# A change to a kernel

A Trainium2 kernel in Tile. Each change is traced through the code before it is run; then its result is given, and at the end why.

## The inputs

From the reference program:

~~~python
D_MODEL = 1024
BATCH = 1
SEQ = 1024
DEPTH = 2
A_HEADS = 4
A_KEY_DIM = 128
A_VAL_DIM = 128
A_KEY_WIDTH = A_HEADS * A_KEY_DIM
A_WIDTH = A_HEADS * A_VAL_DIM
HGRN_CHUNK = 64
B_WIDTH = D_MODEL - A_WIDTH
B_BLOCKS = 8
B_BLOCK_DIM = B_WIDTH // B_BLOCKS
B_CONV = 4
RG_C = 8.0
C_HEADS = 16
C_HEAD_DIM = D_MODEL // C_HEADS
Q_BLOCK = 128
D_FF = 2816
FFN_CONV = 3
EPS = 1e-6
N_EVEN = (DEPTH + 1) // 2
N_ODD = DEPTH // 2
EVEN_SIZES = (A_KEY_WIDTH, A_KEY_WIDTH, A_WIDTH, A_WIDTH, B_WIDTH, B_WIDTH)
EVEN_IN = sum(EVEN_SIZES)
ODD_SIZES = (D_MODEL, D_MODEL, D_MODEL, C_HEADS)
ODD_IN = sum(ODD_SIZES)
kernel_name = 'hybrid_hgrn2_rglru_fox_convffn'
_drawn_inputs = setup_inputs
def setup_inputs(seed: int = 0) -> dict:
    key = jax.random.key(seed)
    ks = jax.random.split(key, 20)
    f32 = jnp.float32
    nrm = jax.random.normal
    a0 = jax.random.uniform(ks[11], (N_EVEN, B_WIDTH), f32, 0.9 ** (1.0 / RG_C), 0.999 ** (1.0 / RG_C))
    return {
        'x': nrm(ks[0], (BATCH, SEQ, D_MODEL), f32),
        'norm_gains': 1.0 + 0.1 * nrm(ks[1], (DEPTH, 4, D_MODEL), f32),
        'even_w_in': nrm(ks[2], (N_EVEN, D_MODEL, EVEN_IN), f32) * D_MODEL ** -0.5,
        'hgrn_lb_logits': 0.1 * nrm(ks[3], (DEPTH + 1, A_KEY_WIDTH), f32),
        'hgrn_norm': 1.0 + 0.1 * nrm(ks[4], (N_EVEN, A_WIDTH), f32),
        'rg_conv_w': nrm(ks[5], (N_EVEN, B_CONV, B_WIDTH), f32) * B_CONV ** -0.5,
        'rg_conv_b': 0.01 * nrm(ks[6], (N_EVEN, B_WIDTH), f32),
        'rg_wa': nrm(ks[7], (N_EVEN, B_BLOCKS, B_BLOCK_DIM, B_BLOCK_DIM), f32) * B_BLOCK_DIM ** -0.5,
        'rg_ba': 0.01 * nrm(ks[8], (N_EVEN, B_WIDTH), f32),
        'rg_wx': nrm(ks[9], (N_EVEN, B_BLOCKS, B_BLOCK_DIM, B_BLOCK_DIM), f32) * B_BLOCK_DIM ** -0.5,
        'rg_bx': 0.01 * nrm(ks[10], (N_EVEN, B_WIDTH), f32),
        'rg_lambda': jnp.log(a0) - jnp.log1p(-a0),
        'even_w_out': nrm(ks[12], (N_EVEN, A_WIDTH + B_WIDTH, D_MODEL), f32) * (A_WIDTH + B_WIDTH) ** -0.5,
        'odd_w_in': nrm(ks[13], (N_ODD, D_MODEL, ODD_IN), f32) * D_MODEL ** -0.5,
        'fox_f_bias': jax.random.uniform(ks[14], (N_ODD, C_HEADS), f32, 1.0, 5.0),
        'odd_w_out': nrm(ks[15], (N_ODD, D_MODEL, D_MODEL), f32) * D_MODEL ** -0.5,
        'ffn_w_up': nrm(ks[16], (DEPTH, D_MODEL, 2 * D_FF), f32) * D_MODEL ** -0.5,
        'ffn_conv_w': nrm(ks[17], (DEPTH, FFN_CONV, 2 * D_FF), f32) * FFN_CONV ** -0.5,
        'ffn_conv_b': 0.01 * nrm(ks[18], (DEPTH, 2 * D_FF), f32),
        'ffn_w_down': nrm(ks[19], (DEPTH, D_FF, D_MODEL), f32) * D_FF ** -0.5,
    }
def setup_inputs(seed=0):
    import zlib
    import numpy as np
    out = dict(_drawn_inputs(seed))
    spreads = {}
    factors = {'hgrn_lb_logits': 8.0, 'rg_ba': 34.946, 'rg_bx': 25.755, 'ffn_conv_b': 4.76}
    for name, (base, spread) in spreads.items():
        noise = np.random.default_rng([zlib.crc32(name.encode()), seed]).standard_normal(out[name].shape)
        drawn = base * np.exp(spread * noise) if base else spread * noise
        out[name] = __import__('jax').numpy.asarray(drawn.astype(out[name].dtype))
    for name, factor in factors.items():
        out[name] = (out[name] * factor).astype(out[name].dtype)
    return out
~~~

## The kernel

This version passes the check below. Parts that the changes do not touch are left out, as marked.

~~~python
from contextlib import ExitStack
import concourse.bass as bass
import concourse.tile as tile
from concourse import mybir
from concourse.masks import make_identity
from concourse._compat import with_exitstack
F32 = mybir.dt.float32
F32R = mybir.dt.float32r
I32 = mybir.dt.int32
U8 = mybir.dt.uint8
AF = mybir.ActivationFunctionType
ALU = mybir.AluOpType
AX = mybir.AxisListType
PSUM = bass.MemoryType.PSUM
DRAM = bass.MemoryType.DRAM
P = 128
D = 1024
T = 1024
KT = D // P
HT = 512
NH = T // HT
# ... lines 22 to 39 left out
    rg_bx: bass.AP,
    rg_lambda: bass.AP,
    even_w_out: bass.AP,
    odd_w_in: bass.AP,
    fox_f_bias: bass.AP,
    odd_w_out: bass.AP,
    ffn_w_up: bass.AP,
    ffn_conv_w: bass.AP,
    ffn_conv_b: bass.AP,
    ffn_w_down: bass.AP,
    out: bass.AP,
):
    nc = tc.nc
    act, dve, pe, pool = nc.scalar, nc.vector, nc.tensor, nc.gpsimd
    const = ctx.enter_context(tc.tile_pool(name="const", bufs=1))
    dram = ctx.enter_context(tc.tile_pool(name="dram", bufs=1, space=DRAM))
    hpool = ctx.enter_context(tc.tile_pool(name="hpool", bufs=4))
    rawp = ctx.enter_context(tc.tile_pool(name="rawp", bufs=3))
# ... lines 58 to 65 stand in the diff
        return psp.tile([P, 4, P], F32, tag="tr", name="tr")
    def scoped(name, bufs, space=None):
        kw = {} if space is None else {"space": space}
        return tc.tile_pool(name=name, bufs=bufs, reuse_waits="tile", **kw)
    x_rows = [x[0, t * P : (t + 1) * P, :] for t in range(8)]
    out_rows = [out[0, t * P : (t + 1) * P, :] for t in range(8)]
    mids = [
        [dram.tile([P, D], F32, tag=f"mid{i}_{t}", name=f"mid{i}_{t}") for t in range(8)]
        for i in range(3)
    ]
    ident = const.tile([P, P], F32, name="ident")
    make_identity(nc, ident)
    def rsqrt(v, n, tagp):
        y = small.tile([P, n], F32, tag=f"ry{n}", name=f"ry_{tagp}")
        c = small.tile([P, n], F32, tag=f"rc{n}", name=f"rc_{tagp}")
        dve.tensor_scalar(
            out=y.bitcast(I32), in0=v.bitcast(I32), scalar1=-0.5, scalar2=float(0x5F3759DF),
            op0=ALU.mult, op1=ALU.add,
        )
        for _ in range(3):
            dve.tensor_tensor(out=c, in0=y, in1=y, op=ALU.mult)
            dve.scalar_tensor_tensor(out=c, in0=c, scalar=-0.5, in1=v, op0=ALU.mult, op1=ALU.mult)
            dve.scalar_tensor_tensor(out=y, in0=c, scalar=1.5, in1=y, op0=ALU.add, op1=ALU.mult)
        return y
    def log1p_into(o, e, tmp, tmp2):
        dve.tensor_scalar(out=tmp, in0=e, scalar1=2.0, scalar2=None, op0=ALU.add)
        dve.reciprocal(out=tmp, in_=tmp)
        dve.tensor_tensor(out=tmp, in0=tmp, in1=e, op=ALU.mult)
        dve.tensor_tensor(out=tmp2, in0=tmp, in1=tmp, op=ALU.mult)
        dve.tensor_scalar(out=o, in0=tmp2, scalar1=1.0 / 15.0, scalar2=None, op0=ALU.mult)
# ... lines 96 to 109 stand in the diff
        dve.tensor_tensor(out=lo, in0=src, in1=hi.bitcast(F32), op=ALU.subtract)
    def mm3(o, wh, wl, xh, xl, start, stop):
# ... lines 112 to 125 stand in the diff
            for i in range(NH)
        ]
    def gain_bcast(pl, l, i, which):
        g = pl.tile([P, D], F32, tag=which, name=f"gain{l}{i}")
        nc.gpsimd.dma_start(out=g, in_=norm_gains[l, i].partition_broadcast(P))
        return g
    def moments(n, parts):
        ss = small.tile([P, n], F32, tag=f"m{n}", name="ss")
        srcs = parts if isinstance(parts, list) else [parts]
        if len(srcs) == 2:
            dve.tensor_tensor(out=ss, in0=srcs[0], in1=srcs[1], op=ALU.add)
            dve.tensor_scalar(out=ss, in0=ss, scalar1=1.0 / D, scalar2=EPS, op0=ALU.mult, op1=ALU.add)
        else:
            dve.tensor_scalar(out=ss, in0=srcs[0], scalar1=1.0 / D, scalar2=EPS, op0=ALU.mult, op1=ALU.add)
        return rsqrt(ss, n, "m")
    def pre_norm(ts, xts, g, h, slot):
        n = len(ts)
        ss = small.tile([P, n], F32, tag=f"ss{n}", name="ss")
        hts = []
        for i in range(n):
            ht = slot("ht")
            act.activation(out=ht, in_=xts[i], func=AF.Square, accum_out=ss[:, i : i + 1])
            hts.append(ht)
        rs = moments(n, ss)
        for i, t in enumerate(ts):
# ... lines 151 to 154 left out
            hh, hl = h[t // 4]
            c0 = (t % 4) * P
            for q in range(2):
                tp = tr()
                for k in range(4):
                    pe.transpose(tp[:, k, :], ht[:, (4 * q + k) * P : (4 * q + k + 1) * P], ident)
                split(hh[:, 4 * q : 4 * q + 4, c0 : c0 + P], hl[:, 4 * q : 4 * q + 4, c0 : c0 + P], tp)
    def tok_proj(half, tiles, wsrc, xsrc, gpost, dst, np_, ps, slot, tail, group):
        nk = len(tiles)
        y0 = []
        ss0 = small.tile([P, 4], F32, tag="ss0", name="ss0")
        ss1 = small.tile([P, 4], F32, tag="ss1", name="ss1")
        for nh in range(2):
            acc = [ps.tile([P, HT], F32, tag="dn", name="dn", bufs=4) for _ in range(4)]
            for k in range(nk):
                w = load_split(wsrc(k, nh), 1)
                at = tiles[k]
                for tt in range(4):
                    ah = at[:, 0, tt * P : (tt + 1) * P]
                    al = at[:, 1, tt * P : (tt + 1) * P]
                    mm3(acc[tt], ah, al, w[:, 0, 0], w[:, 1, 0], k == 0, k == nk - 1)
            if nh == 0:
                for tt in range(4):
                    y = np_.tile([P, HT], F32, tag="y0", name="y0", bufs=4)
                    act.activation(out=y, in_=acc[tt], func=AF.Square, accum_out=ss0[:, tt : tt + 1])
                    dve.tensor_tensor(out=y, in0=acc[tt], in1=gpost[:, :HT], op=ALU.mult)
                    y0.append(y)
                continue
            for t0 in range(0, 4, group):
                tts = range(t0, t0 + group)
                y1s, xts = [], []
                for tt in tts:
                    y1 = slot("y1")
                    act.activation(out=y1[:, HT:], in_=acc[tt], func=AF.Square, accum_out=ss1[:, tt : tt + 1])
                    y1s.append(y1)
                rs = moments(group, [ss0[:, t0 : t0 + group], ss1[:, t0 : t0 + group]])
                for i, tt in enumerate(tts):
# ... lines 192 to 195 left out
                    dve.tensor_tensor(out=y1[:, HT:], in0=acc[tt], in1=gpost[:, HT:], op=ALU.mult)
                    for cs, src in ((slice(0, HT), y0[tt]), (slice(HT, D), y1[:, HT:])):
                        dve.scalar_tensor_tensor(
                            out=y1[:, cs], in0=src, scalar=r, in1=xt[:, cs], op0=ALU.mult, op1=ALU.add
                        )
                    nc.sync.dma_start(out=dst[t], in_=y1)
                    xts.append(y1)
# ... lines 203 to 205 left out
    def ffn(l, h, xsrc, dst, hn):
        with scoped(f"f{l}", 1) as fp, scoped(f"fps{l}", 1, PSUM) as ps:
            gpost = gain_bcast(fp, l, 3, "gpost")
            slot = lambda nm: fp.tile([P, D], F32, tag="act", name=nm, bufs=FT + 2)
# ... lines 210 to 212 left out
            for half in range(NH):
                acts = []
                for f in range(FT):
                    conv = []
                    for s in range(2):
                        c = s * FT + f
                        wt = load_cols(ffn_w_up[l], c * P)
                        u = pj()
                        proj_cols(u, wt, h, half)
                        y = fp.tile([P, HT], F32, tag=f"cv{s}", name=f"cv{s}", bufs=2 - s)
                        act.activation(
                            out=y, in_=u, func=AF.Identity, scale=cw[:, 2, c : c + 1], bias=cw[:, 3, c : c + 1]
                        )
                        for d in (1, 2):
                            wcol = cw[:, 2 - d, c : c + 1]
                            dve.scalar_tensor_tensor(
                                out=y[:, d:], in0=u[:, : HT - d], scalar=wcol, in1=y[:, d:],
                                op0=ALU.mult, op1=ALU.add,
                            )
                            if half:
                                dve.scalar_tensor_tensor(
                                    out=y[:, :d], in0=halo[:, c, 2 - d :], scalar=wcol, in1=y[:, :d],
                                    op0=ALU.mult, op1=ALU.add,
                                )
                        if not half:
                            dve.tensor_copy(halo[:, c, :], u[:, HT - 2 :])
                        conv.append(y)
# ... lines 240 to 242 left out
                    a = fp.tile([P, 2, HT], F32R, tag="act", name="act", bufs=FT + 2)
                    split(a[:, 0], a[:, 1], gt)
                    acts.append(a)
                tok_proj(
                    half, acts,
                    lambda k, nh: ffn_w_down[l, k * P : (k + 1) * P, nh * HT : (nh + 1) * HT].unsqueeze(1),
                    xsrc, gpost, dst, fp, ps, slot, tail, 2,
# ... lines 250 to 256 left out
    fb = const.tile([16, 1], F32, name="fb")
    h = new_h()
    with scoped("i0", 2) as ip:
        g = ip.tile([P, D], F32, tag="gpre", name="g00", bufs=1)
        nc.gpsimd.dma_start(out=g, in_=norm_gains[0, 0].partition_broadcast(P))
        for t0 in range(0, 8, 2):
            xts = []
            for t in (t0, t0 + 1):
                xt = ip.tile([P, D], F32, tag="xt", name="xt", bufs=8)
                nc.sync.dma_start(out=xt, in_=x_rows[t])
                xts.append(xt)
            pre_norm([t0, t0 + 1], xts, g, h, lambda nm: ip.tile([P, D], F32, tag="ht", name=nm, bufs=4))
# ... lines 269 to 283 left out
        tv = pj()[:, :P]
        pe.transpose(tv, vt, ident)
# ... lines 286 to 312 left out
        dve.reciprocal(out=mx, in_=mx)
# ... lines 314 to 332 left out
    with scoped("mix0", 1) as mp:
# ... lines 334 to 337 left out
        with scoped("t0", 1) as tp, scoped("ps0", 1, PSUM) as ps:
# ... lines 339 to 356 left out
            def block_diag(c):
                ws = []
# ... lines 359 to 369 left out
            def hgrn(hd):
                wf = load_cols(w_in, 512 + hd * P)
                keep = []
                lb_c, lbm_c = lb1[:, hd : hd + 1], lbm[:, hd : hd + 1]
                for half in range(NH):
# ... lines 375 to 385 left out
                    k1 = tmp("k1", 2)
# ... lines 387 to 400 left out
                wq = load_cols(w_in, hd * P)
# ... lines 402 to 410 left out
                wv = load_cols(w_in, 1024 + hd * P)
                vs = []
                for half in range(NH):
                    o = pj()
                    proj_cols(o, wv, h, half)
                    vT = tmp("s", 4)
# ... lines 417 to 421 left out
                    act.copy(v, t)
                    vs.append(v)
                wg = load_cols(w_in, 1536 + hd * P)
                sgs = []
                for half in range(NH):
                    o = pj()
                    proj_cols(o, wg, h, half)
                    sg = tmp("sg", 2)
                    act.activation(out=sg, in_=o, func=AF.Sigmoid)
                    sgs.append(sg)
                prev = None
                for half in range(NH):
                    fg, k1, kt = keep[half]
                    q, v, sg = qd[half], vs[half], sgs[half]
                    st = tr()
                    for i in range(4):
                        cs = slice(i * P, (i + 1) * P)
                        pe.matmul(st[:, i, :], k1[:, cs], q[:, cs], start=True, stop=True)
                    sc = scz
                    dve.copy_predicated(sc, mask, st)
                    states = []
                    ups = [ps.tile([P, 4, P], F32, tag="u", name="u", bufs=2) for _ in range(2)]
                    for n in range(8):
                        r0 = 64 * (n % 2)
                        pe.matmul(
                            ups[n % 2][:, n // 2, :], kt[r0 : r0 + 64, n // 2, :], v[r0 : r0 + 64, n // 2, :],
                            start=True, stop=True,
                        )
                    for n in range(8):
                        states.append(prev)
                        s = tp.tile([P, P], F32, tag="S", name="S", bufs=9)
                        u = ups[n % 2][:, n // 2, :]
                        if prev is None:
                            dve.tensor_copy(s, u)
                        else:
                            dve.scalar_tensor_tensor(
                                out=s, in0=prev, scalar=fg[:, 64 * n + 63 : 64 * n + 64], in1=u,
                                op0=ALU.mult, op1=ALU.add,
                            )
                        prev = s
                    om = ps.tile([P, 4, P], F32, tag="o", name="o", bufs=1)
                    for i in range(4):
                        pe.matmul(om[:, i, :], sc[:, i, :], v[:, i, :], start=True, stop=False, skip_group_check=True)
                        for e2 in range(2):
                            s = states[2 * i + e2]
                            if s is None:
                                continue
                            c0 = i * P + 64 * e2
                            pe.matmul(
                                om[64 * e2 : 64 * e2 + 64, i, :], q[:, c0 : c0 + 64], s,
                                start=False, stop=(e2 == 1), skip_group_check=True,
# ... lines 473 to 475 left out
                    ss = small.tile([P, 4], F32, tag="ss4", name="ss4")
                    dve.tensor_reduce(out=ss, in_=on, axis=AX.X, op=ALU.add)
                    dve.tensor_scalar(out=ss, in0=ss, scalar1=1.0 / P, scalar2=EPS, op0=ALU.mult, op1=ALU.add)
# ... lines 479 to 482 left out
                    oT = tr()
                    for i in range(4):
                        pe.transpose(oT[:, i, :], on[:, i, :], ident)
                    dve.scalar_tensor_tensor(
                        out=sg, in0=oT.rearrange("p a b -> p (a b)"), scalar=hg[:, hd : hd + 1], in1=sg,
# ... lines 488 to 490 left out
                    split(m[:, 0], m[:, 1], sg)
            rh = tp.tile([P, 4, 3], F32, tag="rh", name="rh")
            hs = {}
            def rg_x(c):
                wx = load_cols(w_in, 2048 + c * P)
                cc = slice(c, c + 1)
                bd = block_diag(c)
                prev = None
                for half in range(NH):
                    o = pj()
                    proj_cols(o, wx, h, half)
                    xf = tmp("xf")
                    act.activation(out=xf, in_=o, func=AF.Identity, scale=cvw[:, 3, cc], bias=cvb[:, cc])
                    for d in (1, 2, 3):
                        wcol = cvw[:, 3 - d, cc]
                        dve.scalar_tensor_tensor(
                            out=xf[:, d:], in0=o[:, : HT - d], scalar=wcol, in1=xf[:, d:],
                            op0=ALU.mult, op1=ALU.add,
                        )
                        if half:
                            dve.scalar_tensor_tensor(
                                out=xf[:, :d], in0=rh[:, c, 3 - d :], scalar=wcol, in1=xf[:, :d],
                                op0=ALU.mult, op1=ALU.add,
                            )
                    if not half:
                        dve.tensor_copy(rh[:, c, :], o[:, HT - 3 :])
                    gates = []
                    for nm, w, bias in (("a", bd[0], rba), ("x", bd[1], rbx)):
                        gp = ps.tile([P, HT], F32, tag="g", name="g", bufs=1)
                        pe.matmul(gp, w, xf, start=True, stop=True)
                        gt = tmp(f"g{nm}")
                        act.activation(out=gt, in_=gp, func=AF.Sigmoid, bias=bias[:, cc])
                        gates.append(gt)
# ... lines 524 to 526 left out
                    act.activation(out=a, in_=ra, func=AF.Exp, scale=sp8n[:, cc])
# ... lines 528 to 530 left out
                    dve.scalar_tensor_tensor(out=w, in0=w, scalar=1.0, in1=ra, op0=ALU.add, op1=ALU.mult)
                    act.activation(out=w, in_=w, func=AF.Sqrt)
                    dve.tensor_tensor(out=w, in0=w, in1=ix, op=ALU.mult)
                    hh = tmp("hs", 3)
                    dve.tensor_tensor_scan(
                        hh, a, w, 0.0 if prev is None else prev[:, HT - 1 : HT], ALU.mult, ALU.add
                    )
                    prev = hh
                    hs[c, half] = hh
            def rg_y(c):
                wy = load_cols(w_in, 2560 + c * P)
                for half in range(NH):
                    o = pj()
                    proj_cols(o, wy, h, half)
                    gy = tmp("s", 4)
                    act.activation(out=gy, in_=o, func=AF.Gelu_apprx_tanh)
                    hh = hs.pop((c, half))
                    dve.tensor_tensor(out=gy, in0=gy, in1=hh, op=ALU.mult)
                    m = mix[4 + c][half]
                    split(m[:, 0], m[:, 1], gy)
# ... lines 551 to 562 left out
        h2 = new_h()
        with scoped("n0", 1) as np_, scoped("psn0", 1, PSUM) as ps:
            gpost = gain_bcast(np_, 0, 1, "gpost")
            slot = lambda nm: np_.tile([P, D], F32, tag="sl", name=nm, bufs=8)
            ps_t = tail_to(h2, gain_bcast(np_, 0, 2, "gpre"), slot)
            for half in range(NH):
                tok_proj(
                    half, [mix[k][half] for k in range(8)],
                    lambda k, nh: even_w_out[0, k * P : (k + 1) * P, nh * HT : (nh + 1) * HT].unsqueeze(1),
                    x_rows, gpost, mids[0], np_, ps, slot, ps_t, 2,
                )
    h3 = new_h()
    ffn(0, h2, mids[0], mids[1], h3)
    w_in1 = odd_w_in[0]
    with ExitStack() as st1:
        od = [[dram.tile([P, HT], F32, tag=f"od{j}_{i}", name=f"od{j}_{i}") for i in range(NH)] for j in range(8)]
        with scoped("a1", 1) as ap, scoped("aps", 1, PSUM) as ps:
# ... lines 580 to 587 stand in the diff
            prefix = pfx.rearrange("p (a b) -> p a b", b=8)
            pool.memset(negs, 1.0)
            pool.affine_select(
                out=negs, in_=negs, pattern=[[1, P]], compare_op=ALU.is_gt, fill=0.0,
                base=0, channel_multiplier=-1,
            )
            dve.tensor_copy(cmask, negs)
            pool.memset(negs, NEG)
            pool.memset(ones, 1.0)
            pool.memset(prefix, 1.0)
            pool.affine_select(
                out=prefix, in_=prefix, pattern=[[8, 16], [1, 8]], compare_op=ALU.is_gt, fill=0.0,
                base=0, channel_multiplier=-1,
            )
            pool.affine_select(
# ... lines 603 to 771 stand in the diff
            slot = lambda nm: np_.tile([P, D], F32, tag="sl", name=nm, bufs=8)
            ps_t = tail_to(h4, gain_bcast(np_, 1, 2, "gpre"), slot)
            for half in range(NH):
                ms = []
                for j in range(8):
                    m = np_.tile([P, 2, HT], F32R, tag="m1", name="m1", bufs=14)
                    oj = rawp.tile([P, HT], F32, tag="raw", name="oj")
                    nc.sync.dma_start(out=oj, in_=od[j][half])
                    split(m[:, 0], m[:, 1], oj)
                    ms.append(m)
                tok_proj(
                    half, ms,
                    lambda k, nh: odd_w_out[0, k * P : (k + 1) * P, nh * HT : (nh + 1) * HT].unsqueeze(1),
                    mids[1], gpost, mids[2], np_, ps, slot, ps_t, 2,
                )
    ffn(1, h4, mids[2], out_rows, None)
_INS = [
# ... lines 789 to 793 left out
def kernel(**inputs):
# ... lines 795 to 797 left out
    from concourse import mybir as _mybir
    from concourse.bass_utils import run_bass_kernel_spmd as _run
    nc = _bacc.Bacc("TRN2", target_bir_lowering=False, num_devices=1)
    arrays, args = {}, []
    for name in _INS:
        a = _np.ascontiguousarray(inputs[name])
        arrays[f"in_{name}_dram"] = a
        args.append(nc.dram_tensor(f"in_{name}_dram", a.shape, _mybir.dt.from_np(a.dtype), kind="ExternalInput").ap())
    for i, (shape, dtype) in enumerate(_OUTS):
        dt = _mybir.dt.from_np(_np.dtype(dtype))
        args.append(nc.dram_tensor(f"out_{i}_dram", shape, dt, kind="ExternalOutput").ap())
# ... lines 809 to 813 left out
~~~

## The check

Each version is built for the chip and then run in the instruction-level simulator with its race detector on. The run must end, and the outputs must be finite and agree with the reference within bounds. A version can fail by a data race, a semaphore race, a deadlock, NaN or inf, wrong values, a read of memory that it has not written, or a refusal by the build. The simulator fills memory that was never written with NaN and refuses most reads of bytes that still belong to an earlier tile. Tile gives a tile its slot at its first write; tiles of one tag take their slots in the order in which the code first writes them, while other ready work may be reordered; a deadlock over slots is found when the kernel is built.

## Change 1, to the kernel above

~~~diff
--- before.py
+++ after.py
@@ -58,8 +58,7 @@
     wp = ctx.enter_context(tc.tile_pool(name="wp", bufs=4))
     small = ctx.enter_context(tc.tile_pool(name="small", bufs=3))
     psp = ctx.enter_context(tc.tile_pool(name="psp", bufs=2, space=PSUM))
-    wps = [wp]
-    turn = [0]
+    low = [False]
     def pj():
         return psp.tile([P, HT], F32, tag="pj", name="pj")
     def tr():
@@ -96,14 +95,16 @@
         for n in (13, 11, 9, 7, 5, 3):
             dve.scalar_tensor_tensor(out=o, in0=o, scalar=1.0 / n, in1=tmp2, op0=ALU.add, op1=ALU.mult)
         dve.scalar_tensor_tensor(out=o, in0=o, scalar=1.0, in1=tmp, op0=ALU.add, op1=ALU.mult)
-    def load_split(src, a):
+    def load_split(src, a, alloc=None):
         b = HT // a
         raw = rawp.tile([P, a, b], F32, tag="raw", name="raw")
         nc.sync.dma_start(out=raw, in_=src)
-        turn[0] += 1
-        hl = wps[turn[0] % len(wps)].tile([P, 2, a, b], F32R, tag="hl", name="hl")
+        if alloc is None:
+            hl = wp.tile([P, 2, a, b], F32R, tag="hl", name="hl")
+        else:
+            hl = alloc([P, 2, a, b])
         act.copy(hl[:, 0], raw)
-        dve.tensor_tensor(out=hl[:, 1], in0=raw, in1=hl[:, 0].bitcast(F32), op=ALU.subtract)
+        (pool if low[0] else dve).tensor_tensor(out=hl[:, 1], in0=raw, in1=hl[:, 0].bitcast(F32), op=ALU.subtract)
         return hl
     def split(hi, lo, src):
         act.copy(hi, src)
@@ -112,14 +113,18 @@
         pe.matmul(o, wh, xh, start=start, stop=False)
         pe.matmul(o, wh, xl, start=False, stop=False)
         pe.matmul(o, wl, xh, start=False, stop=stop)
-    def load_cols(w, c0):
+    def load_cols(w, c0, alloc=None):
         wr = w[:, c0 : c0 + P].rearrange("(k p) c -> p k c", p=P)
-        return [load_split(wr[:, 4 * i : 4 * i + 4, :], 4) for i in range(2)]
-    def proj_cols(o, wt, h, half):
+        return [load_split(wr[:, 4 * i : 4 * i + 4, :], 4, alloc) for i in range(2)]
+    def proj_steps(o, wt, h, half):
         hh, hl = h[half]
         for k in range(KT):
             w = wt[k // 4]
             mm3(o, w[:, 0, k % 4], w[:, 1, k % 4], hh[:, k, :], hl[:, k, :], k == 0, k == KT - 1)
+            yield
+    def proj_cols(o, wt, h, half):
+        for _ in proj_steps(o, wt, h, half):
+            pass
     def new_h():
         return [
             tuple(hpool.tile([P, KT, HT], F32R, tag="hT", name=f"h{s}{i}") for s in "hl")
@@ -580,8 +585,8 @@
             qa = dram.tile([16, 4, T], F32R, tag="qa", name="qa")
             ka = dram.tile([16, 4, T], F32R, tag="ka", name="ka")
             zd = dram.tile([16, T], F32, tag="zd", name="zd")
-            segs = ap.tile([P, 8, P], F32, tag="pt", name="segs", bufs=4)
-            crs = ap.tile([P, 5, P], F32R, tag="pt", name="crs", bufs=4)
+            segs = ap.tile([P, 8, P], F32, tag="pt", name="segs", bufs=3)
+            crs = ap.tile([P, 5, P], F32R, tag="pt", name="crs", bufs=3)
             cmask = ap.tile([P, P], U8, tag="cmask", name="cmask")
             negs = ap.tile([P, P], F32, tag="negs", name="negs")
             z, e, s1, s2, ls, ones, pfx, c = (segs[:, i, :] for i in range(8))
@@ -603,169 +608,273 @@
                 out=prefix, in_=prefix, pattern=[[-8, 16], [0, 8]], compare_op=ALU.is_ge, fill=0.0,
                 base=0, channel_multiplier=1,
             )
-            wf = wp.tile([P, KT, P], F32R, tag="hl", name="wf")
-            wr = rawp.tile([P, KT, 16], F32, tag="raw", name="wfr")
-            nc.sync.dma_start(out=wr, in_=w_in1[:, 3072:3088].rearrange("(k p) c -> p k c", p=P))
-            pool.memset(wf.bitcast(F32), 0.0)
-            split(wf[:, :, 0:16], wf[:, :, 32:48], wr)
-            for half in range(NH):
-                o = pj()
-                hh, hl = h3[half]
-                for k in range(KT):
-                    pe.matmul(o, wf[:, k, :], hh[:, k, :], start=(k == 0), stop=False)
-                    pe.matmul(o, wf[:, k, :], hl[:, k, :], start=False, stop=(k == KT - 1))
-                zt = ap.tile([16, HT], F32, tag="p", name="zt", bufs=2)
-                act.copy(zt, o[32:48, :])
-                dve.scalar_tensor_tensor(out=zt, in0=o[0:16, :], scalar=fb, in1=zt, op0=ALU.add, op1=ALU.add)
-                nc.sync.dma_start(out=zd[:, half * HT : (half + 1) * HT], in_=zt)
-            nc.sync.dma_start(out=z, in_=zd.rearrange("h (s c) -> (h s) c", c=P))
-            dve.scalar_tensor_tensor(out=e, in0=z, scalar=-1.0, in1=z, op0=ALU.mult, op1=ALU.min)
-            act.activation(out=e, in_=e, func=AF.Exp)
-            log1p_into(ls, e, s1, s2)
-            dve.tensor_scalar(out=z, in0=z, scalar1=0.0, scalar2=None, op0=ALU.min)
-            dve.scalar_tensor_tensor(out=ls, in0=ls, scalar=-2.0, in1=z, op0=ALU.mult, op1=ALU.add)
-            dve.tensor_tensor_scan(s1, ones, ls, 0.0, ALU.mult, ALU.add)
-            off = pj()
-            pe.matmul(off[:, 0:2], pfx, s1[:, P - 2 : P], start=True, stop=True)
-            offs = small.tile([P, 1], F32, tag="offs", name="offs", bufs=1)
-            dve.tensor_copy(offs, off[:, 1:2])
-            for n, (sign, dst, r0) in enumerate(((1.0, qa, 2), (-1.0, ka, 0))):
-                dve.tensor_scalar(out=c, in0=s1, scalar1=offs, scalar2=sign, op0=ALU.add, op1=ALU.mult)
-                split(crs[:, 2 * n], crs[:, 2 * n + 1], c)
-                for i in range(2):
-                    nc.gpsimd.dma_start(
-                        out=dst[:, r0 + i, :].rearrange("h (s c) -> h s c", c=P), in_=crs[:, 2 * n + i, :]
-                    )
-            onr = crs[:, 4, :]
-            dve.tensor_copy(onr, ones)
-            for dst, r0 in ((qa, 0), (ka, 2)):
-                for i in range(2):
-                    nc.gpsimd.dma_start(
-                        out=dst[:, r0 + i, :].rearrange("h (s c) -> h s c", c=P), in_=onr
-                    )
-            def project(j):
-                wq = load_cols(w_in1, j * P)
-                q1 = [ap.tile([P, T], F32R, tag="q1", name="q1", bufs=4) for _ in range(2)]
-                q2 = [ap.tile([P, T], F32R, tag="q2", name="q2", bufs=4) for _ in range(2)]
-                for i in range(2):
-                    nc.gpsimd.dma_start(out=q2[i][64:68, :], in_=qa[2 * j + i])
+            def small_tile(tag, n, bufs, dt=F32):
+                return ap.tile([P, n], dt, tag=tag, name=tag, bufs=bufs)
+            def forget_gates():
+                wf = wp.tile([P, KT, P], F32R, tag="hl", name="wf")
+                wr = rawp.tile([P, KT, 16], F32, tag="raw", name="wfr")
+                nc.sync.dma_start(out=wr, in_=w_in1[:, 3072:3088].rearrange("(k p) c -> p k c", p=P))
+                pool.memset(wf.bitcast(F32), 0.0)
+                split(wf[:, :, 0:16], wf[:, :, 32:48], wr)
                 for half in range(NH):
                     o = pj()
-                    proj_cols(o, wq, h3, half)
-                    cs = slice(half * HT, (half + 1) * HT)
+                    hh, hl = h3[half]
+                    for k in range(KT):
+                        pe.matmul(o, wf[:, k, :], hh[:, k, :], start=(k == 0), stop=False)
+                        pe.matmul(o, wf[:, k, :], hl[:, k, :], start=False, stop=(k == KT - 1))
+                    zt = ap.tile([16, HT], F32, tag="vT", name="zt", bufs=1)
+                    act.copy(zt, o[32:48, :])
+                    dve.scalar_tensor_tensor(out=zt, in0=o[0:16, :], scalar=fb, in1=zt, op0=ALU.add, op1=ALU.add)
+                    nc.sync.dma_start(out=zd[:, half * HT : (half + 1) * HT], in_=zt)
+                nc.sync.dma_start(out=z, in_=zd.rearrange("h (s c) -> (h s) c", c=P))
+                dve.scalar_tensor_tensor(out=e, in0=z, scalar=-1.0, in1=z, op0=ALU.mult, op1=ALU.min)
+                act.activation(out=e, in_=e, func=AF.Exp)
+                log1p_into(ls, e, s1, s2)
+                dve.tensor_scalar(out=z, in0=z, scalar1=0.0, scalar2=None, op0=ALU.min)
+                dve.scalar_tensor_tensor(out=ls, in0=ls, scalar=-2.0, in1=z, op0=ALU.mult, op1=ALU.add)
+                dve.tensor_tensor_scan(s1, ones, ls, 0.0, ALU.mult, ALU.add)
+                onr = crs[:, 4, :]
+                dve.tensor_copy(onr, ones)
+                for dst, r0 in ((qa, 0), (ka, 2)):
                     for i in range(2):
-                        mine = slice(64 * i, 64 * i + 64)
-                        oth = slice(64 - 64 * i, 128 - 64 * i)
-                        act.mul(q1[i][mine, cs], o[mine, :], 0.125)
-                        act.mul(q1[i][oth, cs], o[mine, :], 0.125)
-                        dve.scalar_tensor_tensor(
-                            out=q2[i][0:64, cs], in0=o[mine, :], scalar=0.125,
-                            in1=q1[i][mine, cs].bitcast(F32), op0=ALU.mult, op1=ALU.subtract,
+                        nc.gpsimd.dma_start(out=dst[:, r0 + i, :].rearrange("h (s c) -> h s c", c=P), in_=onr)
+            def forget_gates2():
+                off = pj()
+                pe.matmul(off[:, 0:2], pfx, s1[:, P - 2 : P], start=True, stop=True)
+                offs = small.tile([P, 1], F32, tag="offs", name="offs", bufs=1)
+                dve.tensor_copy(offs, off[:, 1:2])
+                for n, (sign, dst, r0) in enumerate(((1.0, qa, 2), (-1.0, ka, 0))):
+                    dve.tensor_scalar(out=c, in0=s1, scalar1=offs, scalar2=sign, op0=ALU.add, op1=ALU.mult)
+                    split(crs[:, 2 * n], crs[:, 2 * n + 1], c)
+                    for i in range(2):
+                        nc.gpsimd.dma_start(
+                            out=dst[:, r0 + i, :].rearrange("h (s c) -> h s c", c=P), in_=crs[:, 2 * n + i, :]
                         )
-                wk = load_cols(w_in1, D + j * P)
-                k1 = [ap.tile([P, T], F32R, tag="k1", name="k1", bufs=4) for _ in range(2)]
-                k2 = [ap.tile([P, T], F32R, tag="k2", name="k2", bufs=4) for _ in range(2)]
+            proj = {}
+            later = []
+            MINE = [slice(0, 64), slice(64, 128)]
+            def evac_q(j, half, o):
+                cs = slice(half * HT, (half + 1) * HT)
+                q1, q2 = proj[j]["q"]
                 for i in range(2):
-                    nc.gpsimd.dma_start(out=k2[i][64:68, :], in_=ka[2 * j + i])
-                for half in range(NH):
-                    o = pj()
-                    proj_cols(o, wk, h3, half)
-                    cs = slice(half * HT, (half + 1) * HT)
-                    for i in range(2):
-                        mine = slice(64 * i, 64 * i + 64)
-                        oth = slice(64 - 64 * i, 128 - 64 * i)
-                        act.copy(k1[i][mine, cs], o[mine, :])
-                        dve.tensor_tensor(
-                            out=k1[i][oth, cs], in0=o[mine, :], in1=k1[i][mine, cs].bitcast(F32), op=ALU.subtract
-                        )
-                        act.copy(k2[i][0:64, cs], o[mine, :])
-                wv = load_cols(w_in1, 2 * D + j * P)
-                vs = [ap.tile([P, 8, P], F32R, tag="v", name="v", bufs=4) for _ in range(2)]
-                for half in range(NH):
-                    o = pj()
-                    proj_cols(o, wv, h3, half)
-                    vT = ap.tile([P, HT], F32, tag="vT", name="vT", bufs=1)
-                    act.copy(vT, o)
-                    t = tr()
+                    mine, oth = MINE[i], MINE[1 - i]
+                    act.mul(q1[i][mine, cs], o[mine, :], 0.125)
+                    nc.sync.dma_start(out=q1[i][oth, cs].bitcast(F32), in_=q1[i][mine, cs].bitcast(F32))
+                    dve.scalar_tensor_tensor(
+                        out=q2[i][0:64, cs], in0=o[mine, :], scalar=0.125,
+                        in1=q1[i][mine, cs].bitcast(F32), op0=ALU.mult, op1=ALU.subtract,
+                    )
+            def evac_k(j, half, o):
+                cs = slice(half * HT, (half + 1) * HT)
+                k1, k2 = proj[j]["k"]
+                for i in range(2):
+                    mine, oth = MINE[i], MINE[1 - i]
+                    act.copy(k1[i][mine, cs], o[mine, :])
+                    nc.sync.dma_start(out=k2[i][0:64, cs].bitcast(F32), in_=k1[i][mine, cs].bitcast(F32))
+                    dve.tensor_tensor(
+                        out=k1[i][oth, cs], in0=o[mine, :], in1=k1[i][mine, cs].bitcast(F32), op=ALU.subtract
+                    )
+            def evac_v(j, half, o):
+                vT = small_tile("vT", HT, 1)
+                act.copy(vT, o)
+                vs = proj[j]["v"]
+                def finish():
+                    t = pj().rearrange("p (a b) -> p a b", b=P)
                     for i in range(4):
                         pe.transpose(t[:, i, :], vT[:, i * P : (i + 1) * P], ident)
                     kb = slice(4 * half, 4 * half + 4)
                     for i in range(2):
-                        mine = slice(64 * i, 64 * i + 64)
-                        oth = slice(64 - 64 * i, 128 - 64 * i)
+                        mine, oth = MINE[i], MINE[1 - i]
                         split(vs[i][:, kb, mine], vs[i][:, kb, oth], t[:, :, mine])
-                return q1, q2, k1, k2, vs
-            def attend(j, i, q1, q2, k1, k2, v, oT):
-                mine = slice(64 * i, 64 * i + 64)
-                oth = slice(64 - 64 * i, 128 - 64 * i)
-                for g4 in range(4):
-                    pr = []
+                    if half:
+                        proj[j]["ready"] = True
+                later.append([4, finish])
+            EVAC = {"q": evac_q, "k": evac_k, "v": evac_v}
+            COL = {"q": 0, "k": D, "v": 2 * D}
+            def run_later(force=False):
+                for it in later:
+                    it[0] -= 1
+                while later and (force or later[0][0] <= 0):
+                    later.pop(0)[1]()
+            def project(j, order):
+                pr = proj[j] = {"ready": False, "scores": False}
+                ws = {}
+                par = "eo"[j % 2]
+                for nm, half in order:
+                    if nm not in ws:
+                        alloc = None
+                        if j == 0 and nm == "v":
+                            alloc = lambda shape: ap.tile(shape, F32R, tag="vo", name="w0", bufs=2)
+                        ws[nm] = load_cols(w_in1, COL[nm] + j * P, alloc)
+                        if nm == "v":
+                            pr["v"] = [
+                                ap.tile([P, 8, P], F32R, tag=f"v{par}", name="v", bufs=2) for _ in range(2)
+                            ]
+                        else:
+                            pr[nm] = [
+                                [small_tile(f"{nm}{n}{par}", T, 2, F32R) for _ in range(2)] for n in (1, 2)
+                            ]
+                    o = pj()
+                    for _ in proj_steps(o, ws[nm], h3, half):
+                        run_later()
+                        yield
+                    EVAC[nm](j, half, o)
+                    if nm == "k" and half:
+                        pr["scores"] = True
+                        if j:
+                            aug(j)
+            def aug(j):
+                for nm, src in (("q", qa), ("k", ka)):
+                    for i in range(2):
+                        nc.gpsimd.dma_start(out=proj[j][nm][1][i][64:68, :], in_=src[2 * j + i])
+            GORD = [(0, 0), (1, 3), (0, 1), (1, 2), (1, 1), (0, 2), (1, 0), (0, 3)]
+            LOOK = 3
+            def attention():
+                groups = [(j, i, g4) for j in range(8) for i, g4 in GORD]
+                units, pieces = [], []
+                for gi, (j, i, g4) in enumerate(groups):
+                    first = len(units)
+                    units += [(gi, u) for u in range(g4 + 1)]
                     for b in (2 * g4, 2 * g4 + 1):
-                        nk = (b + 1) * P
-                        qs = slice(b * P, nk)
-                        nm = small.tile([P, 2], F32, tag="nm", name="nm")
-                        sm = small.tile([P, 2], F32, tag="sm", name="sm")
-                        p = ap.tile([P, T], F32, tag="p", name="p", bufs=2)
-                        lgs = []
-                        for c, c0 in enumerate(range(0, nk, HT)):
-                            n = min(HT, nk - c0)
-                            cs = slice(c0, c0 + n)
-                            lg = ps.tile([P, HT], F32, tag="lg", name="lg", bufs=3)
-                            pe.matmul(lg[:, :n], q1[:, qs], k1[:, cs], start=True, stop=False)
-                            pe.matmul(lg[:, :n], q2[0:68, qs], k2[0:68, cs], start=False, stop=True)
-                            if c0 + n == nk:
-                                dve.copy_predicated(lg[:, n - P : n], cmask, negs)
-                            dve.tensor_reduce(
-                                out=nm[:, c : c + 1], in_=lg[:, :n], axis=AX.X, op=ALU.max, negate=True
-                            )
-                            lgs.append((lg, n, cs))
-                        if len(lgs) == 2:
-                            dve.tensor_tensor(out=nm[:, 0:1], in0=nm[:, 0:1], in1=nm[:, 1:2], op=ALU.min)
-                        for c, (lg, n, cs) in enumerate(lgs):
-                            act.activation(
-                                out=p[:, cs], in_=lg[:, :n], func=AF.Exp, bias=nm[:, 0:1], accum_out=sm[:, c : c + 1]
-                            )
-                        if len(lgs) == 2:
-                            dve.tensor_tensor(out=sm[:, 0:1], in0=sm[:, 0:1], in1=sm[:, 1:2], op=ALU.add)
-                        sm = sm[:, 0:1]
-                        dve.reciprocal(out=sm, in_=sm)
-                        dve.tensor_scalar(out=p[:, :nk], in0=p[:, :nk], scalar1=sm, scalar2=None, op0=ALU.mult)
-                        pr.append(p)
-                    o = ps.tile([P, 256], F32, tag="o", name="o", bufs=1)
-                    for u in range(g4 + 1):
-                        last = u == g4
-                        t = tr().rearrange("p a b -> p (a b)")
-                        kb = 2 * u
-                        for e2 in range(2):
-                            pe.transpose(t[:, e2 * P : e2 * P + P], pr[e2][:, kb * P : kb * P + P], ident)
-                        n = 256
-                        for e2 in ((1,) if last else (0, 1)):
-                            pe.transpose(t[:, n : n + P], pr[e2][:, kb * P + P : kb * P + 2 * P], ident)
-                            n += P
-                        pt = ap.tile([P, 2, HT], F32R, tag="pt", name="pt", bufs=4)
-                        split(pt[:, 0, :n], pt[:, 1, :n], t[:, :n])
-                        for s in range(2):
-                            pe.matmul(
-                                o, v[:, kb, :], pt[:, s, 0:256], start=(u == 0 and s == 0), stop=False,
-                                skip_group_check=True,
-                            )
-                        oc = o[:, 128:256] if last else o
-                        for s in range(2):
-                            pe.matmul(
-                                oc, v[:, kb + 1, :], pt[:, s, 256:n], start=False, stop=(last and s == 1),
-                                skip_group_check=True,
-                            )
-                    gs = slice(256 * g4, 256 * g4 + 256)
-                    ot = ap.tile([P, 256], F32, tag="ot", name="ot", bufs=1)
-                    act.copy(ot[mine, :], o[oth, :])
-                    dve.tensor_tensor(out=oT[mine, gs], in0=o[mine, :], in1=ot[mine, :], op=ALU.add)
-                    if g4 % 2 and i:
-                        nc.sync.dma_start(out=od[j][g4 // 2], in_=oT[:, (g4 // 2) * HT : (g4 // 2 + 1) * HT])
-            for j in range(8):
-                q1, q2, k1, k2, vs = project(j)
-                oT = ap.tile([P, T], F32, tag="oT", name="oT")
-                for i in range(2):
-                    attend(j, i, q1[i], q2[i], k1[i], k2[i], vs[i], oT)
+                        for c0 in range(0, (b + 1) * P, HT):
+                            pieces.append([first - LOOK, gi, b, c0])
+                nxt, cnt = 10**9, 0
+                for pc in reversed(pieces):
+                    st_ = min(pc[0], nxt)
+                    if st_ == nxt and cnt == 2:
+                        st_ -= 1
+                    cnt = cnt + 1 if st_ == nxt else 1
+                    nxt = pc[0] = st_
+                prs = [{} for _ in groups]
+                outs = {}
+                pend = []
+                def score(gi, b, c0):
+                    j, i, g4 = groups[gi]
+                    q1, q2 = (proj[j]["q"][n][i] for n in range(2))
+                    k1, k2 = (proj[j]["k"][n][i] for n in range(2))
+                    nk = (b + 1) * P
+                    qs = slice(b * P, nk)
+                    st = prs[gi].setdefault(b, {"lgs": []})
+                    if c0 == 0:
+                        st["nm"] = small.tile([P, 2], F32, tag="nm", name="nm", bufs=6)
+                        st["sm"] = small.tile([P, 2], F32, tag="sm", name="sm", bufs=6)
+                        st["p"] = small_tile("pl", T, 3) if b >= 4 else small_tile("ps", HT, 2)
+                    nm, sm, p = st["nm"], st["sm"], st["p"]
+                    n = min(HT, nk - c0)
+                    cs = slice(c0, c0 + n)
+                    lg = ps.tile([P, HT], F32, tag="lg", name="lg", bufs=3)
+                    pe.matmul(lg[:, :n], q1[:, qs], k1[:, cs], start=True, stop=False)
+                    pe.matmul(lg[:, :n], q2[0:68, qs], k2[0:68, cs], start=False, stop=True)
+                    if c0 + n == nk:
+                        dve.copy_predicated(lg[:, n - P : n], cmask, negs)
+                    x0 = c0 // HT
+                    dve.tensor_reduce(
+                        out=nm[:, x0 : x0 + 1], in_=lg[:, :n], axis=AX.X, op=ALU.max, negate=True
+                    )
+                    lgs = st["lgs"]
+                    lgs.append((lg, n, cs))
+                    if c0 + n < nk:
+                        return
+                    if len(lgs) == 2:
+                        dve.tensor_tensor(out=nm[:, 0:1], in0=nm[:, 0:1], in1=nm[:, 1:2], op=ALU.min)
+                    for x0, (lg, n, cs) in enumerate(lgs):
+                        act.activation(
+                            out=p[:, cs], in_=lg[:, :n], func=AF.Exp, bias=nm[:, 0:1], accum_out=sm[:, x0 : x0 + 1]
+                        )
+                    if len(lgs) == 2:
+                        dve.tensor_tensor(out=sm[:, 0:1], in0=sm[:, 0:1], in1=sm[:, 1:2], op=ALU.add)
+                    dve.reciprocal(out=sm[:, 0:1], in_=sm[:, 0:1])
+                    dve.tensor_scalar(out=p[:, :nk], in0=p[:, :nk], scalar1=sm[:, 0:1], scalar2=None, op0=ALU.mult)
+                def turn_unit(gi, u):
+                    j, i, g4 = groups[gi]
+                    pr = [prs[gi][2 * g4 + e2]["p"] for e2 in range(2)]
+                    last = u == g4
+                    t = tr().rearrange("p a b -> p (a b)")
+                    kb = 2 * u
+                    for e2 in range(2):
+                        pe.transpose(t[:, e2 * P : e2 * P + P], pr[e2][:, kb * P : kb * P + P], ident)
+                    n = 256
+                    for e2 in ((1,) if last else (0, 1)):
+                        pe.transpose(t[:, n : n + P], pr[e2][:, kb * P + P : kb * P + 2 * P], ident)
+                        n += P
+                    pt = ap.tile([P, 2, HT], F32R, tag="pt", name="pt", bufs=3)
+                    split(pt[:, 0, :n], pt[:, 1, :n], t[:, :n])
+                    return gi, u, pt, n
+                def weigh_unit(gi, u, pt, n):
+                    j, i, g4 = groups[gi]
+                    v = proj[j]["v"][i]
+                    mine, oth = MINE[i], MINE[1 - i]
+                    last = u == g4
+                    kb = 2 * u
+                    if u == 0:
+                        outs[gi] = ps.tile([P, 256], F32, tag="o", name="o", bufs=1)
+                    o = outs[gi]
+                    for s in range(2):
+                        pe.matmul(
+                            o, v[:, kb, :], pt[:, s, 0:256], start=(u == 0 and s == 0), stop=False,
+                            skip_group_check=True,
+                        )
+                    oc = o[:, 128:256] if last else o
+                    for s in range(2):
+                        pe.matmul(
+                            oc, v[:, kb + 1, :], pt[:, s, 256:n], start=False, stop=(last and s == 1),
+                            skip_group_check=True,
+                        )
+                    if last:
+                        ot = small_tile("ot", 256, 3)
+                        act.copy(ot[mine, :], o[oth, :])
+                        dve.tensor_tensor(out=ot[mine, :], in0=o[mine, :], in1=ot[mine, :], op=ALU.add)
+                        c0 = 256 * (g4 % 2)
+                        nc.sync.dma_start(out=od[j][g4 // 2][mine, c0 : c0 + 256], in_=ot[mine, :])
+                at = 0
+                for n in range(len(units) + 1):
+                    while at < len(pieces) and pieces[at][0] <= n:
+                        _, gi, b, c0 = pieces[at]
+                        at += 1
+                        yield groups[gi][0], "s", n
+                        score(gi, b, c0)
+                    if n < len(units):
+                        yield groups[units[n][0]][0], "t", n
+                        pend.append(turn_unit(*units[n]))
+                    if len(pend) == 2 or n == len(units):
+                        yield groups[pend[0][0]][0], "w", n
+                        weigh_unit(*pend.pop(0))
+            with tc.manual_schedule(engines={nc.tensor.engine}):
+                def fill():
+                    for j in range(1, 8):
+                        yield from project(j, [(nm, half) for nm in "qkv" for half in range(NH)])
+                    run_later(True)
+                    yield
+                first = project(0, [(nm, half) for half in range(NH) for nm in "qkv"])
+                for n, _ in enumerate(first):
+                    if n == 23:
+                        forget_gates()
+                run_later(True)
+                low[0] = True
+                filler = fill()
+                for n in range(8):
+                    next(filler)
+                forget_gates2()
+                aug(0)
+                for n in range(20):
+                    next(filler)
+                done = 28
+                credit, rate, cur = 0.0, 0.0, -1
+                for j, kind, n in attention():
+                    pos = n - 20 * (n // 20)
+                    if n // 20 > cur:
+                        cur = n // 20
+                        rate = max(48 * (cur + 1) - done, 0) / 54.0
+                    credit += rate if pos < 17 else 0.75
+                    while credit >= 1.0:
+                        credit -= 1.0
+                        if next(filler, 0) != 0:
+                            done += 1
+                    while j not in proj or not proj[j]["ready" if kind == "w" else "scores"]:
+                        if next(filler, 0) == 0:
+                            break
+                        done += 1
+            low[0] = False
         h4 = new_h()
         with scoped("n1", 1) as np_, scoped("psn1", 1, PSUM) as ps:
             gpost = gain_bcast(np_, 1, 1, "gpost")
~~~

### Trace

1. The diff, hunk by hunk.
- Hunk 1 drops `wps` and `turn` and adds `low`.
- Hunk 2: `load_split` gets `alloc`, takes `hl` from `wp` by default, and can put the low-half subtraction on `pool`.
- Hunk 3: `load_cols` passes `alloc`; `proj_cols` is now driven by the generator `proj_steps`.
- Hunk 4: tag `pt` goes from 4 slots to 3 for `segs` and `crs`.
- Hunk 5: the forget gates become `forget_gates` and `forget_gates2`. Projections become generators with tags `q1e` to `k2o`, `ve` and `vo`. Scores use `pl` (3 slots) and `ps` (2 slots). Outputs go straight from `ot` to `od`. TensorE is put under `manual_schedule`.

2. Hunk 1. Could a removed name still be read? The printed lines that used `wps` and `turn` are all in the diff. Left-out lines cannot be checked here.

3. Hunk 2. Is `pool.tensor_tensor(out=hl[:, 1], in0=raw, in1=hl[:, 0].bitcast(F32), op=ALU.subtract)` legal on GpSimd? `raw` and `hl` are both in SBUF. The PSUM page of the Trainium skill bars GpSimd only from PSUM operands, so the operands are allowed. `low[0]` is set only after project 0 and is reset after the schedule block.

4. Hunk 3. `mm3` keeps its start and stop flags, k == 0 and k == KT - 1. With KT = 8, one projection yields 8 times. The matmuls are those of the old `proj_cols`.

5. Hunk 4. `segs` and `crs` take two of the three `pt` slots. The first weight tile `pt` comes from `turn_unit`, after `forget_gates2` and `aug(0)` in code order. One slot is free at once, and the other two follow when the gates end. Nothing in `forget_gates2` needs a later `pt`. This closes.

6. Space. Old tags in `ap`, leaving out the unchanged `cmask` and `negs`: q1, q2, k1, k2 at 4 x 4 KiB = 64; v 16; pt 16; p 8; vT 2; oT 4; ot 1: 111 KiB. New, leaving out the same two: eight q/k tags of 2 x 4 = 64; ve and vo 16; pt 12; pl 12; ps 4; vT 2; ot 3: 113 KiB. Growth is about 2 KiB plus small statistics tiles. The full total cannot be formed from the printed lines. PSUM: pj 2, tr 2, lg 3, o 1 makes 8 banks, exactly the number there is.

7. Hunk 5, start of the schedule. `first = project(0, [(nm, half) for half in range(NH) for nm in "qkv"])` gives the order q0, k0, v0, q1, k1, v1. Yields 0 to 7 belong to q0, 8 to 15 to k0, 16 to 23 to v0, 24 to 31 to q1, 32 to 39 to k1 and 40 to 47 to v1.

8. Weight slots. `wp` has `bufs=4`. At q0, `load_cols` makes two `hl` tiles, [P, 2, 4, 128] at 4 KiB: slots 1 and 2. At k0 it makes two more: slots 3 and 4. At v0 the `alloc` lambda sends both tiles to tag `vo`, so `hl` is not touched. `ws` keeps all of them, because q1, k1 and v1 use the same tiles. wq[0] is last read at yield 27 (q1, k = 3), wq[1] at 31, wk[0] at 35 and wk[1] at 39.

9. At n == 23 `forget_gates()` is called: after the last v0 matmul, before `EVAC["v"]` and before q1. Its first line is `wf = wp.tile([P, KT, P], F32R, tag="hl", name="wf")`, a fifth `hl` tile. Its first write is `pool.memset(wf.bitcast(F32), 0.0)`, and at that write it needs a slot. Is any of the four free? All four hold weights with readers still to come. The earliest release is wq[0], after the q1 matmuls for k = 0 to 3.

10. Can q1 run ahead of the gates? Each matmul of the gates reads `wf[:, k, :]`, so each waits for the memset. In code order those 32 matmuls stand before q1's. Under `tc.manual_schedule(engines={nc.tensor.engine})` TensorE should keep code order, so q1 waits behind them. How strictly that call holds the order is not printed, so a second path is needed.

11. Second path: the accumulator tag `pj`. Code order of its tiles is q0, k0, v0, gate half 0, gate half 1, q1. Tiles of one tag are first written in code order, and the first write of each is its k = 0 matmul. So q1's `o` cannot be started before both gate accumulators, and these need `wf`. The cycle is: `wf` waits for wq[0]; wq[0] waits for q1; q1 waits for the gate matmuls; the gate matmuls wait for `wf`. It holds even if TensorE could be reordered.

12. Does anything break it? A pool of other weights would, but `alloc` is given only for v of j == 0, and the `wf` line names `wp` outright. In the old code the gates ran before any `load_cols` of this block, so `wf` found slots released by the feed-forward part; now it comes while q and k are held. No alternative slot exists.

13. The other one-slot tag near this spot: `zt` now uses `vT`, bufs 1. Code order is zt half 0, zt half 1, then v0's `vT`, since `EVAC` resumes after the call. v0's accumulator holds one `pj` slot meanwhile and both gate halves pass through the other. `zt` is freed by its DMA to `zd`. This would run by itself if `wf` existed.

14. Briefly, the rest. For j >= 1 each `load_cols` takes two `hl` slots in order q, k, v, with both halves of one kind back to back, so slots turn over. `vo` holds the two w0 tiles until v1, then the v tiles of j = 1, which come later in code order. `evac_q` fills `q1[i][oth]` by DMA from `mine`, the same values as the old second `act.mul`. `evac_k` does the same for `k2`. Rows 64:68 of `q2` and `k2` come from `aug`, after `forget_gates2` for j = 0. These show no earlier fault.

15. Weighing. The cycle over tag `hl` needs no particular timing: four slots, four live tiles and a fifth wanted by instructions that precede the releasing reads. It arises while slots are allotted, so it should be found when the kernel is built. Space remains unproven but grew little. Forecast: a deadlock over slots, at `wf`.

Verdict before the run: it deadlocks (chance of passing: 4 in 100).

### Result

The version deadlocked.

~~~text
DeadlockException: Deadlock detected!
Tile wf_9775 (needed by I-9778, InstMemset from kernel.py::617) is waiting for a slot of tag 'hl' of pool 'wp' (bufs=4); all of that tag's slots are held by hl_9650, hl_9655, hl_9695, hl_9700.
Tile raw_10049 (needed by I-10050, InstDMACopy from kernel.py::101) is waiting for a slot of tag 'raw' (without tag= or offset=, a tile's tag is its name) of pool 'rawp' (bufs=3); all of that tag's slots are held by raw_9955, raw_9960, wfr_9776.
If the tiles on a line above must be live at the same time, raise bufs= for their tag or give some of them another tag.
  line 918, in kernel: with _tile.TileContext(nc) as tc:
~~~

## Trying a fix

Steps 9 to 11 found it: `wf_9775`, at memset I-9778, lacks an `hl` slot, and hl_9650, hl_9655, hl_9695, hl_9700 are the four weights. `wfr_9776` on the `raw` line follows. `wf` needs storage free at n == 23; the unused 4 KiB `pl` slots supply it without growth.

~~~diff
--- before.py
+++ after.py
@@ -612,5 +612,5 @@
                 return ap.tile([P, n], dt, tag=tag, name=tag, bufs=bufs)
             def forget_gates():
-                wf = wp.tile([P, KT, P], F32R, tag="hl", name="wf")
+                wf = ap.tile([P, KT, P], F32R, tag="pl", name="wf", bufs=3)
                 wr = rawp.tile([P, KT, 16], F32, tag="raw", name="wfr")
                 nc.sync.dma_start(out=wr, in_=w_in1[:, 3072:3088].rearrange("(k p) c -> p k c", p=P))
~~~

`wf` takes a fresh `pl` slot, and its last readers, the 32 gate matmuls, precede every `score` in code, so the slot returns before attention needs all three. No tag grows: `wf` and a `pl` tile are both 4 KiB. Remaining risks are faults the build never reached: the run-ahead of scores over three `pl` and two `ps` slots, where the turn that releases a slot follows soon on TensorE, and the GpSimd subtraction. A pass is likely. Chance of passing: 82 in 100.

The patched version passed the check.

The pass confirms that `wf` in a `pl` slot removes the cycle and that the space and slot run-ahead doubted in the forecast hold under the check; the patched version was not run on a chip. The patch cures the fault for the check. It gives up no part of the change, since every `score` comes later in code order. Tag `k1o`, with two 4 KiB slots first needed by project 1, should also serve by the same argument.

## Why change 1 failed

The deciding rule, from the code and the message, is that tiles of a tag that must be live together may not exceed its `bufs`: once all its slots are held, a further tile wanted by instructions that the releasing reads must wait for can never get a slot. Before the change the gates ran ahead of any `load_cols` of this block, so `wf` found slots that earlier work would release without waiting for the gates.

On a chip. The build stops while the instructions are being ordered, so no program exists and nothing reaches a chip.

The trace in hindsight. Step 9 decided the case by counting four live `hl` tiles and a fifth wanted. Steps 10 and 11 closed the cycle twice, through TensorE's order and through `pj`. Step 12 ruled out another slot within that tag; a slot under another tag was what the repair used.

The second line, on tag `raw`, was not foreseen, though it is a consequence of the first.

Step 6 left the space total open and step 10 the strictness of `manual_schedule`. The patched version keeps the new tags and adds no slot, so its pass settles the space doubt for the build; how strictly the order is held stays open and is not needed for the cycle. Step 2 rested on left-out lines, and the pass answers that too. Steps 5, 13 and 14 named no second fault, and none appeared.

To carry over. When a change moves a block that allocates from a shared tag, count the tiles of that tag still live at its new place, and check whether the reads that free them must come after the block, through an engine's order, a data dependency or another tag's order.
